# A change to a kernel

A Trainium2 kernel in raw Bass. Each change is traced through the code before it is run; then its result is given, and at the end why.

## The inputs

From the reference program:

~~~python
D_MODEL = 1024
BATCH = 1
SEQ = 1024
DEPTH = 1
CHUNK = 64
HEAD_DIM = 64
A_HEADS = 8
A_KV_HEADS = 2
A_GROUP = A_HEADS // A_KV_HEADS
WINDOW = 128
WINDOW_CHUNKS = WINDOW // CHUNK
BAND = WINDOW_CHUNKS * CHUNK
B_HEADS = 4
B_V_DIM = 2 * HEAD_DIM
Q_BLOCK = 128
A_Q = A_HEADS * HEAD_DIM
A_KV = A_KV_HEADS * HEAD_DIM
B_QK = B_HEADS * 2 * HEAD_DIM
B_V = B_HEADS * B_V_DIM
D_MIX = A_Q + B_V
D_IN = A_Q + 2 * A_KV + 2 * B_QK + B_V
SPLITS = [A_Q, A_Q + A_KV, A_Q + 2 * A_KV, A_Q + 2 * A_KV + B_QK, A_Q + 2 * A_KV + 2 * B_QK]
N_BUCKETS = 32
MAX_DISTANCE = 128
D_FF = 2816
CONV_WIDTH = 3
D_PLE = 256
NEG_INF = -1e30
EPS = 1e-6
kernel_name = 'hybrid_swa_sink_diffattn_convffn_block'
_drawn_inputs = setup_inputs
def setup_inputs(seed: int = 0) -> dict:
    key = jax.random.key(seed)
    ks = jax.random.split(key, 20)
    f32 = jnp.float32
    nrm = lambda k, shp, sc: jax.random.normal(k, shp, f32) * sc
    return {
        'x': nrm(ks[0], (BATCH, SEQ, D_MODEL), 1.0),
        'p': nrm(ks[1], (DEPTH, BATCH, SEQ, D_PLE), 1.0),
        'w_in': nrm(ks[2], (DEPTH, D_MODEL, D_IN), D_MODEL ** -0.5),
        'w_out': nrm(ks[3], (DEPTH, D_MIX, D_MODEL), D_MIX ** -0.5),
        'sinks': nrm(ks[4], (DEPTH, A_HEADS), 0.5),
        'lambda_q': nrm(ks[5], (DEPTH, 2, HEAD_DIM), 0.1),
        'lambda_k': nrm(ks[6], (DEPTH, 2, HEAD_DIM), 0.1),
        'subln_gain': 1.0 + nrm(ks[7], (DEPTH, B_V_DIM), 0.02),
        'rel_bias': nrm(ks[8], (N_BUCKETS, A_HEADS + B_HEADS), 0.5),
        'norm_mix': 1.0 + nrm(ks[9], (DEPTH, D_MODEL), 0.02),
        'norm_ffn': 1.0 + nrm(ks[10], (DEPTH, D_MODEL), 0.02),
        'norm_ple': 1.0 + nrm(ks[11], (DEPTH, D_MODEL), 0.02),
        'w_ffn_in': nrm(ks[12], (DEPTH, D_MODEL, 2 * D_FF), D_MODEL ** -0.5),
        'conv_w': nrm(ks[13], (DEPTH, CONV_WIDTH, D_FF), CONV_WIDTH ** -0.5),
        'conv_b': nrm(ks[14], (DEPTH, D_FF), 0.01),
        'w_ffn_out': nrm(ks[15], (DEPTH, D_FF, D_MODEL), D_FF ** -0.5),
        'w_ple': nrm(ks[16], (DEPTH, D_PLE, D_MODEL), D_PLE ** -0.5),
        'w_ple_gate': nrm(ks[17], (DEPTH, D_MODEL, D_MODEL), D_MODEL ** -0.5),
        'norm_final': 1.0 + nrm(ks[18], (D_MODEL,), 0.02),
    }
def setup_inputs(seed=0):
    import zlib
    import numpy as np
    out = dict(_drawn_inputs(seed))
    spreads = {}
    factors = {'sinks': 64.0,
     'subln_gain': 5.159,
     'norm_mix': 2.819,
     'norm_ffn': 4.352,
     'norm_ple': 64.0,
     'conv_b': 25.338,
     'norm_final': 8.444}
    for name, (base, spread) in spreads.items():
        noise = np.random.default_rng([zlib.crc32(name.encode()), seed]).standard_normal(out[name].shape)
        drawn = base * np.exp(spread * noise) if base else spread * noise
        out[name] = __import__('jax').numpy.asarray(drawn.astype(out[name].dtype))
    for name, factor in factors.items():
        out[name] = (out[name] * factor).astype(out[name].dtype)
    return out
~~~

## The kernel

This version passes the check below. Parts that the changes do not touch are left out, as marked.

~~~python
import math
from contextlib import ExitStack
import numpy as np
import concourse.bass as bass
from concourse import mybir
F32 = mybir.dt.float32
F32R = mybir.dt.float32r
ALU = mybir.AluOpType
ACT = mybir.ActivationFunctionType
AX = mybir.AxisListType
P = 128
D = 1024
SEQ = 1024
KD = D // P
NT = SEQ // P
CHUNK = 64
NCH = SEQ // CHUNK
HD = 64
AH, AKV, BH = 8, 2, 4
# ... lines 20 to 22 left out
DPLE = 256
KP = DPLE // P
# ... lines 25 to 29 left out
HALF = 512
# ... lines 31 to 36 left out
SPLIT3 = ((0, 0), (0, 1), (1, 0))
# ... lines 38 to 48 left out
def build(nc, x, p, w_in, w_out, sinks, lambda_q, lambda_k, subln_gain, rel_bias, norm_mix, norm_ffn,
# ... lines 50 to 61 left out
    first = ExitStack()
    act_t = sb(first, "act_t", [P, 2, KD, SEQ], F32R)
    first.close()
    act_f = sb(ctx, "act_f", [P, 2 * KD * SEQ])
    ident = sb(ctx, "ident", [P, P])
    cols = sb(ctx, "cols", [P, 4 * NF])
    stat = sb(ctx, "stat", [P, 64])
    ps = ctx.enter_context(nc.psum_tensor("ps", [P, 8, HALF], F32))
# ... lines 70 to 95 left out
    e_t = sb(attn, "e_t", [P, 2, 2, SEQ])
    a_t = sb(attn, "a_t", [P, 2, SEQ], F32R)
# ... lines 98 to 114 left out
    wbuf = sb(late, "wbuf", [P, 16 * D], F32R)
    xs = sb(late, "xs", [P, 2, D])
    g_ffn = sb(late, "g_ffn", [P, D])
    a_buf = sb(late, "a_buf", [P, D + 8])
    conv = sb(late, "conv", [P, D])
    gel = sb(late, "gel", [P, D])
# ... lines 121 to 124 left out
    hx = sb(other, "hx", [P, NT, D], F32R)
    wbuf_f = sb(other, "wbuf_f", [P, 16 * D])
# ... lines 127 to 129 left out
    def bits(ap):
        return ap.bitcast(F32)
    def wo(k, part):
        if k < 2:
            return act_t[:, part, 2 + k, :]
        at = {4: (0, 1), 5: (2, 3), 6: (4, 5), 2: (11, 12), 3: (13, 14), 7: (10, 15)}[k][part] * D
        return wbuf[:, at:at + D]
    HALF_X = slice(0, HALF), slice(HALF, SEQ)
# ... lines 138 to 167 left out
    NPROD = len(order)
    nth = {o: i for i, o in enumerate(order)}
    NQ = NF // 2
    NSTEP = 7 * NQ
# ... lines 172 to 188 left out
             ((0, 1), (1, 1)), ((1, 1), (1, 0)), ((1, 0),))
    added = np.cumsum([4 * len(x) for x in QUADS]).tolist()
# ... lines 191 to 198 stand in the diff
        return raw[:, s % 4 // 2, HALF_X[s % 2]]
    O_TILE = (0, 4, 1, 5, 2, 6, 3, 7)
    turn_no = {(1, 0): 1, (2, 0): 2, (3, 0): 3, (1, 1): 4, (4, 0): 5, (2, 1): 6, (3, 1): 7, (1, 2): 8, (4, 1): 9,
               (2, 2): 10, (3, 2): 11, (1, 3): 12, (4, 2): 13, (2, 3): 14, (3, 3): 15, (4, 3): 16}
# ... lines 203 to 214 stand in the diff
    a_scores a_logits a_exp a_probs a_turned a_thi a_tlo a_pv a_ohi a_olo
# ... lines 216 to 222 stand in the diff
    S = type("S", (), sems)
# ... lines 224 to 229 stand in the diff
    tiles = [[(KA0, P)]]
    for s in range(2):
# ... lines 232 to 236 left out
    NTILE = len(tiles)
    NUNIT = 2 * NTILE
    FIRST_UNITS = 7
    w_count = np.cumsum([16 * len(t) for t in tiles]).tolist()
    NA, NBS = 2 * NT, BH * NT
# ... lines 242 to 246 left out
    def turned_with(n):
# ... lines 248 to 250 left out
        return tuple(m for m in ms if 0 <= m < NBS)
    def y_bank(n, m):
# ... lines 253 to 270 stand in the diff
        hh, i = m // NT, m % NT
        if m < VIA_DRAM:
            return mst[:, m % 2, part, 0:P]
        return act_t[:, part, 4 + hh, i * P:(i + 1) * P]
# ... lines 275 to 278 left out
    def tile_dst(j, half, part):
        sl = slice(HALF * half, HALF * (half + 1))
# ... lines 281 to 299 left out
    def row(v, n):
        return bass.AP(v.tensor, v.offset, [[0, P], [1, n]])
    block = ctx.enter_context(nc.Block())
    @block.sync
    def _(sp):
# ... lines 305 to 324 left out
        def load_w(j):
            if j == 0:
                sp.wait_ge(S.wv_lo, 3)
            else:
                sp.wait_ge(S.w_lo, j)
            at = 0
            for c, n in tiles[j]:
                sp.dma_start(w_raw[:, :, at:at + n], w_in_v[:, :, c:c + n]).then_inc(S.w_loaded, 16)
                at += n
# ... lines 334 to 344 left out
        sp.wait_ge(S.tr0, NT)
# ... lines 346 to 353 left out
        for s in range(2):
            for g in range(2):
                for hh in range(2):
                    sp.dma_start(bias_a[HD * hh:HD * hh + HD, s, g, :],
# ... lines 358 to 369 stand in the diff
            if n % 4 == 0:
                load_w(6 + n // 4)
            if n == NA - 1:
                load_w(10)
        def mix_a_back(kt, done):
            g, st = kt // 2, kt % 2
            for l in range(2):
                for e in range(2):
                    at = P * (2 * g + e)
# ... lines 379 to 385 left out
        def residual(t):
            sp.dma_start(h[:, t, :], x[t * P:(t + 1) * P, :]).then_inc(x_again[t], 16)
        def load_wo(j):
            k = WO_ORDER[j]
# ... lines 390 to 395 stand in the diff
            if n in (0, 4):
                load_w(11 + n // 4)
            if n == 10:
                sp.wait_ge(S.a_pv, NA)
# ... lines 400 to 423 stand in the diff
                sp.wait_ge(S.s4, f - 1)
                sp.wait_ge(S.s3, f - 1)
            sp.dma_start(w_tile(f, 0).rearrange("p (k n) -> p k n", k=KD), w_fi[:, :, f * P:(f + 1) * P]
# ... lines 427 to 433 left out
        def store_u(f):
            q = f // 2
            sp.wait_ge(S.u_ready, f + 1)
            if f % 2 == 0:
                if q >= 1:
                    sp.wait_ge(S.u_st, 112 * q)
                sp.dma_start(u_ops[0, q], u_buf(f)[:, 0:HALF]).then_inc(S.u_st, 16)
            else:
                sp.wait_ge(S.u_st, 112 * q + 16)
                sp.dma_start(u_ops[1, q], u_buf(f)[:, 0:HALF]).then_inc(S.u_st, 16)
                sp.dma_start(u_ops[6, q], u_buf(f)[:, HALF:SEQ]).then_inc(S.u_st, 16)
                sp.wait_ge(S.su, 4 * q + 1)
# ... lines 446 to 472 left out
        def load_b(n, q):
# ... lines 474 to 476 left out
            half = n % 2 if n <= 2 else n - 3
# ... lines 478 to 495 left out
        sp.wait_ge(S.prod, nth[5, NF - 1] + 1)
# ... lines 497 to 500 left out
        for s in range(8, NSTEP):
# ... lines 502 to 505 left out
            if s == 9:
                sp.wait_ge(S.prod, nth[3, NF - 1] + 1)
# ... lines 508 to 511 left out
            if 10 <= s <= 13:
# ... lines 513 to 519 stand in the diff
                sp.wait_ge(S.u_st, 112 * NQ)
            for q in range(NQ):
                if s == 16 + 3 * q // 2:
# ... lines 523 to 531 stand in the diff
                    sp.wait_ge(S.op_lo, NPROD + 2 * 5 * NQ)
# ... lines 533 to 547 stand in the diff
        for t in range(NT):
            sp.wait_ge(x_again[t], 48)
        sp.wait_ge(S.u_st, 112 * NQ)
        sp.wait_ge(b_stored[0], 16 * (VIA_DRAM // 2))
        sp.wait_ge(b_stored[1], 16 * (VIA_DRAM // 2))
    @block.gpsimd
    def _(pool):
        nc.gpsimd.memset(ident[:, :], 0.0).then_inc(S.pool_self, 1)
# ... lines 556 to 621 left out
        def su(f):
# ... lines 623 to 668 left out
    def _(act):
        def copy(dst, src, done, scale=1.0):
            nc.scalar.activation(dst, src, ACT.Copy, scale=scale).then_inc(done, 1)
# ... lines 672 to 716 left out
        def unit_hi(u):
            j, half = u // 2, u % 2
            act.wait_ge(S.unit_done, u + 1)
            copy(tile_dst(j, half, 0), unit_src(u), S.unit_hi, unit_scale(j) or 1.0)
# ... lines 721 to 730 stand in the diff
                split_w(next_w[0])
                next_w[0] += 1
        def b_exps(n):
# ... lines 734 to 738 left out
            for m in range(2):
                at = HALF * (1 + 2 * m)
                act.wait_ge(S.b_max, 2 * n + m + 1)
                nc.scalar.activation(e_t[:, pr, m, 0:w], psf[:, at:at + w], ACT.Exp, scale=-1.0,
                                     bias=small[:, o + 2 + m:o + 3 + m],
                                     accum_out=small[:, o + 8 + m:o + 9 + m]).then_inc(S.b_exp, 1)
        def wo_hi(x):
            act.wait_ge(raw_loaded[x % 3], 16 * (x // 3 + 1))
            if x == 0:
                act.wait_ge(S.unit_done, NUNIT)
            if x == 2:
                act.wait_ge(S.b_scores, 2 * (NBS - NT))
            if x == 4:
                act.wait_ge(S.b_scores, 2 * NBS)
            if x == 5:
                act.wait_ge(S.b_pv, NBS)
# ... lines 755 to 759 left out
        for n in range(NA + 3):
            o = 32 * (n % 2)
            if n >= 3:
# ... lines 763 to 766 left out
                copy(mst_a[0:HD, 0, :], ps[0:HD, 6 + m % 2, :], S.a_ohi)
# ... lines 768 to 773 stand in the diff
                for j in range(4):
# ... lines 775 to 782 left out
        def pending_w(n):
            part = b_fill(n - 1) if n >= 1 else None
            if part is not None and part % 2 == 1:
                after_unit(FIRST_UNITS + part // 2)
        for n in range(NBS + 5):
            if 2 <= n <= NBS + 1:
                act.wait_ge(S.b_turned, n - 1)
            for m in turned_with(n - 1):
                act.wait_ge(S.b_yturned, turned_with(n - 1)[-1] + 1)
                if 2 <= m < VIA_DRAM:
                    act.wait_ge(b_stored[m % 2], 16 * (m // 2))
                if m == VIA_DRAM:
                    act.wait_ge(S.unit_done, NUNIT)
# ... lines 796 to 815 left out
            for x in WO_SPLITS.get(n, ()):
                wo_hi(x)
            if 2 <= n < NBS:
                b_exps(n)
# ... lines 820 to 825 stand in the diff
                square(o_t[:, :], sq_out, stat[:, 16 + 3 * (m % 2):17 + 3 * (m % 2)], S.b_sq)
        def op_hi(k):
            if k < 2:
                act.wait_ge(S.oproj, 1)
            elif k < RING:
                act.wait_ge(S.oproj, NT)
            else:
                act.wait_ge(S.prod, user(k - RING) + 1)
# ... lines 834 to 958 left out
        def wg_split(r):
            if r == 0:
# ... lines 961 to 970 stand in the diff
                act.wait_ge(S.tr2, t)
            square(h[:, t, :], xs[:, 0, :], stat[:, 56 + t % 2:57 + t % 2], S.sq2)
# ... lines 973 to 982 stand in the diff
                gelu(NF - 1)
            for k in fills_after(NPROD + s):
                op_hi(k)
            if r == 5 and 1 <= q <= KD:
# ... lines 987 to 991 left out
                ple_norm(1)
# ... lines 993 to 1000 stand in the diff
            if t >= 1 and t + 2 < NT:
                ple_norm(t + 2)
            if t >= 1:
                act.wait_ge(S.h_new, t)
                square(h[:, t - 1, :], conv[:, :], stat[:, 58 + t % 2:59 + t % 2], S.sq3)
            if t < NT:
# ... lines 1007 to 1013 stand in the diff
        self_n = [0]
# ... lines 1015 to 1018 left out
        def low(dst, src, hi, done, scale=None):
            if scale is None:
                ins = nc.vector.tensor_tensor(dst, src, hi.bitcast(F32), ALU.subtract)
            else:
                ins = nc.vector.scalar_tensor_tensor(out=dst, in0=src, scalar=scale, in1=hi.bitcast(F32),
                                                     op0=ALU.mult, op1=ALU.subtract)
            if done is not None:
                ins.then_inc(done, 1)
            return ins
        def mean_eps(src, dst, width, done):
            nc.vector.tensor_scalar(dst, src, 1.0 / width, EPS, ALU.mult, ALU.add).then_inc(done, 1)
# ... lines 1030 to 1036 left out
        def x_lo0(t):
            dve.wait_ge(S.xhi0, t + 1)
            b = 2 * (t % 2)
            sl = slice(t * P, (t + 1) * P)
# ... lines 1041 to 1070 left out
        for j in range(2):
            nc.vector.tensor_tensor(lqk[:, j], lqk[:, j], lqk[:, 2 + j], ALU.mult).then_inc(S.dve_self, 1)
# ... lines 1073 to 1076 left out
        for e in range(2):
            rows = slice(HD * e, HD * e + HD)
# ... lines 1079 to 1081 left out
        nc.vector.tensor_scalar(sinkt[:, 4:8], sinkt[:, 0:4], -1.0, None, ALU.mult).then_inc(S.consts_ready, 1)
        def unit_lo(u):
            j, half = u // 2, u % 2
            dve.wait_ge(S.unit_hi, u + 1)
            low(tile_dst(j, half, 1), unit_src(u), tile_dst(j, half, 0), S.unit_lo,
                unit_scale(j))
        split_w(1)
        for u in range(FIRST_UNITS):
# ... lines 1090 to 1095 stand in the diff
                split_w(next_w[0])
                next_w[0] += 1
# ... lines 1098 to 1108 left out
        def b_diffs(m):
# ... lines 1110 to 1112 left out
            dve.wait_ge(S.b_exp, 2 * m + 2)
# ... lines 1114 to 1120 left out
            nc.vector.scalar_tensor_tensor(out=e_t[:, q, 0, 0:w], in0=e_t[:, q, 1, 0:w],
                                           scalar=small[:, c + 2:c + 3], in1=e_t[:, q, 0, 0:w],
                                           op0=ALU.mult, op1=ALU.add).then_inc(S.b_diff, 1)
        def b_logits(n):
# ... lines 1125 to 1128 left out
            for m in range(2):
                at = HALF * (1 + 2 * m)
# ... lines 1131 to 1134 left out
                nc.vector.tensor_tensor_reduce(
                    out=near, in0=near, in1=bias_b[:, hb, 2 * P - nw:2 * P], scale=1.0,
                    scalar=small[:, o + m:o + m + 1] if w > nw else HIGHEST, op0=ALU.add, op1=ALU.min,
                    accum_out=small[:, o + 2 + m:o + 3 + m]).then_inc(S.b_max, 1)
        def wo_low(x):
# ... lines 1140 to 1149 stand in the diff
                after_unit(FIRST_UNITS + part // 2)
        for n in range(NA + 3):
# ... lines 1152 to 1197 left out
        def pending_w(n):
            part = b_fill(n - 1) if n >= 1 else None
            if part is not None and part % 2 == 1:
                after_unit(FIRST_UNITS + part // 2)
        for n in range(NBS + 5):
# ... lines 1203 to 1215 left out
            part = b_fill(n)
# ... lines 1217 to 1250 left out
        def x_lo(g, j):
# ... lines 1252 to 1254 left out
            if g <= 2:
                sl = slice((j + 4 * (g - 1)) * P, (j + 4 * (g - 1) + 1) * P)
                low(act_t[:, 1, :, sl], src.rearrange("p b (k n) -> p (b k) n", k=4), act_t[:, 0, :, sl], S.xlo1)
            elif g == 3:
                dst = hx[:, :, :].rearrange("p (u j) n -> p u j n", u=2)[:, :, j, :]
                low(dst[:, :, HALF:D], src, dst[:, :, 0:HALF], S.xlo1)
# ... lines 1261 to 1267 stand in the diff
                x_lo(1, 0)
            if i >= 3 and i % 2 == 1:
# ... lines 1270 to 1273 left out
            dve.wait_ge(S.oproj, i + 1)
            nc.vector.tensor_tensor(h[:, t, :], ps[:, b:b + 2, :].rearrange("p b n -> p (b n)"), h[:, t, :],
                                    ALU.add).then_inc(S.h_mid, 1)
# ... lines 1277 to 1279 left out
            nc.vector.scalar_tensor_tensor(out=xs[:, i % 2, :], in0=h[:, t, :], scalar=stat[:, 8 + i:9 + i],
                                           in1=g_ffn[:, :], op0=ALU.mult, op1=ALU.mult).then_inc(S.xs1_ready, 1)
# ... lines 1282 to 1346 left out
        def gated(f):
# ... lines 1348 to 1402 left out
        def h_adds(r, i0, i1):
            for i in range(i0, min(i1, 4 * len(QUADS[r]))):
                m, n = QUADS[r][i // 4]
                t = 4 * m + i % 4
                dve.wait_ge(S.prod, NPROD + NQ * (r + 1))
                if r == 0:
                    dve.wait_ge(x_again[t], 48)
                nc.vector.tensor_tensor(h[:, t, HALF_X[n]], ps[:, banks(r)[i % 4], :], h[:, t, HALF_X[n]], ALU.add
                                        ).then_inc(S.h_fin, 1)
        def ple_norm(t):
            dve.wait_ge(S.sq2, t + 1)
# ... lines 1414 to 1427 stand in the diff
                taps(NF - 1)
            if s == 2:
                gated(NF - 1)
# ... lines 1431 to 1438 left out
            if r == 5 and 1 <= q <= KD:
                dve.wait_ge(S.wg_hi, q)
# ... lines 1441 to 1446 left out
            if (r, q) == (6, 8):
# ... lines 1448 to 1464 stand in the diff
                ple_lo(t + 1)
            if t >= 1 and t + 2 < NT:
                ple_norm(t + 2)
            if t >= 1:
# ... lines 1469 to 1471 left out
                if m >= 1:
                    dve.wait_ge(S.o_stored, 16 * m)
                nc.vector.scalar_tensor_tensor(out=gel[:, :], in0=h[:, m, :], scalar=stat[:, 44 + m:45 + m],
                                               in1=g_fin, op0=ALU.mult, op1=ALU.mult).then_inc(S.o_ready, 1)
    @block.tensor
    def _(pe):
        def mm(dst, lhs, rhs, start, stop):
            return nc.tensor.matmul(dst, lhs, rhs, start=start, stop=stop)
# ... lines 1480 to 1516 left out
        for t in range(2, NT + 1):
# ... lines 1518 to 1524 left out
            if u >= 2:
                pe.wait_ge(S.vlo, u - 1)
            v_proj(u, (0, 1))
        def unit(u, part=None):
            j, half = u // 2, u % 2
            if part != 1:
                pe.wait_ge(S.w_lo, j + 1)
                if u == 0:
                    pe.wait_ge(S.xlo0, NT)
                if u < FIRST_UNITS:
                    if u >= 2:
                        pe.wait_ge(S.unit_lo, u - 1)
                else:
                    pe.wait_ge(S.unit_lo, u)
            for k in range(KD) if part is None else range(KD // 2 * part, KD // 2 * (part + 1)):
                for n, (a, b) in enumerate(SPLIT3):
                    ins = mm(ps[:, unit_bank(u), :], w_sl[:, j % 2, a, k, :],
                             act_t[:, b, k, HALF * half:HALF * (half + 1)],
                             k == 0 and n == 0, k == KD - 1 and n == 2)
# ... lines 1544 to 1568 stand in the diff
            w = P * (i + 1)
            if n == 0:
                pe.wait_ge(S.a_logits, NA)
            if i == 0:
# ... lines 1573 to 1578 stand in the diff
                    for m in range(2):
                        rows = slice(HD * m, HD * m + HD)
                        at = HALF * (1 + 2 * m)
# ... lines 1582 to 1585 left out
        for n in range(NA + 3):
            if n < NA:
# ... lines 1588 to 1590 left out
                if t == 0 and s == 1:
                    pe.wait_ge(S.unit_lo, 10)
                for c in range(2):
                    ch = 2 * t + c
                    k0 = first_key(n, c)
                    for m, (a, b) in enumerate(SPLIT3):
                        for g in range(2):
                            rows = slice(HD * g, HD * g + HD)
# ... lines 1599 to 1602 left out
            if n >= 3:
# ... lines 1604 to 1609 left out
                for g in range(2):
                    for c in range(2):
                        at = P * (2 * g + c)
# ... lines 1613 to 1633 left out
        def y_turn(n):
            for y in turned_with(n - 1):
                pe.wait_ge(S.b_ylo, y + 1)
            for y in turned_with(n):
                pe.wait_ge(S.b_y, y + 1)
                nc.tensor.transpose(y_bank(n, y), y_t[y % 2], ident[:, :]).then_inc(S.b_yturned, 1)
        for n in range(NBS + 2):
            if 2 <= n < NBS:
# ... lines 1642 to 1647 stand in the diff
                pe.wait_ge(S.b_tlo, n - 1)
            y_turn(n)
            if 1 <= n <= NBS:
# ... lines 1651 to 1669 left out
        def oproj(i, rows):
            t = O_TILE[i]
            for k in rows:
                if i <= 1:
# ... lines 1674 to 1679 stand in the diff
                                 wo(k, b)[:, HALF * half:HALF * (half + 1)],
# ... lines 1681 to 1702 stand in the diff
            return ins
        def x_turn(g, j):
# ... lines 1705 to 1710 left out
            elif g == 2:
                pe.wait_ge(S.t_tok, j + 1)
                turn4(t_tmp[1], b)
                turn4(xs[:, 1, HALF:D], b + 1).then_inc(S.tr1, 1)
# ... lines 1715 to 1813 left out
        def step(r, q):
            s = NQ * r + q
            if q == 0:
# ... lines 1817 to 1822 left out
                else:
                    pe.wait_ge(S.h_fin, added[r - 2])
            pe.wait_ge(S.op_lo, NPROD + 2 * s + 2)
            u, w = op(NPROD + 2 * s), op(NPROD + 2 * s + 1)
            for j in range(4):
                for z, (a, b) in enumerate(SPLIT3):
                    ins = mm(ps[:, banks(r)[j], :], u[:, a, j * P:(j + 1) * P], w[:, b, :],
                             q == 0 and z == 0, q == NQ - 1 and z == 2)
# ... lines 1831 to 1842 stand in the diff
                if (r, q) == (6, 4):
                    pe.wait_ge(S.h_fin, added[5])
                    ple_turn(0)
                if (r, q) == (6, 8):
# ... lines 1847 to 1863 stand in the diff
            if t + 2 < NT:
# ... lines 1865 to 1881 stand in the diff
def kernel(**inputs):
# ... lines 1883 to 1890 left out
        elif name not in ('rel_bias', 'norm_final'):
# ... lines 1892 to 1904 left out
~~~

## The check

Each version is built for the chip and then run in the instruction-level simulator with its race detector on. The run must end, and the outputs must be finite and agree with the reference within bounds. A version can fail by a data race, a semaphore race, a deadlock, NaN or inf, wrong values, a read of memory that it has not written, or a refusal by the build. The simulator fills memory that was never written with NaN and refuses most reads of bytes that still belong to an earlier tile. The race detector takes semaphore waits and drains, with what follows from them, as order. Queue order serves between TensorE's matmuls and transposes, except in the row-tile case below; on another engine it does not order a compute instruction's write after an earlier compute instruction's read, whatever the distance. It also counts as data races, when nothing orders them, two engines on one PSUM bank and 32-partition quadrant, reads included; two matmuls from different row tiles of one tiling mode into one bank and quadrant; and two Pool instructions in which different Q7 cores both read or both write the same 16 partitions, the cores being counted from each operand's start partition. A wait on an engine's compute instruction covers its earlier compute instructions. Most reads of SBUF or PSUM bytes last written under another tensor's name are refused, padding included.

## Change 1, to the kernel above

~~~diff
--- before.py
+++ after.py
@@ -191,8 +191,8 @@
     group_bank = ((0, 1, 2, 7), (3, 4, 5, 6))
     def wg_raw(r):
         return act_f[:, (KD + r) * SEQ:(KD + r + 1) * SEQ]
-    def wp_raw(k):
-        return wbuf_f[:, (6 + KP + k) * D:(7 + KP + k) * D]
+    def pw_buf(t):
+        return wbuf_f[:, (8 + t % 2) * D:(9 + t % 2) * D]
     def banks(r):
         return group_bank[r % 2]
     def u_raw(s):
@@ -203,12 +203,40 @@
     def turn_bank(g, j):
         return 4 if turn_no[g, j] % 2 else 6
     ut = wbuf[:, 10 * D:14 * D].rearrange("p (s l n) -> p s l n", s=2, l=2)
-    pt = wbuf[:, 14 * D:15 * D].rearrange("p (s l n) -> p s l n", s=2, l=2)
-    wp = wbuf[:, 6 * D:10 * D].rearrange("p (l k n) -> p l k n", l=2, k=KP)
     g_ple, g_fin = g_ffn, raw[:, 2, :]
-    p_in = xs[:, 1, :].rearrange("p (s n) -> p s n", s=2)
     u_ops = nc.dram_tensor("u_ops", (7, NQ, P, HALF), F32).ap()
     h_mem = nc.dram_tensor("h_mem", (NT, P, D), F32).ap()
+    NITEM = 2 * NT // 2
+    NPU = 2 * NT
+    pw_ops = nc.dram_tensor("pw_ops", (NITEM, P, D), F32).ap()
+    pw_mem = nc.dram_tensor("pw_mem", (NT, P, D), F32).ap()
+    p_all = e_t[:, 0].rearrange("p m (t n) -> p (m t) n", n=DPLE)
+    wp_all = e_t[:, 1]
+    def items_stored(eng):
+        for e in range(2):
+            eng.wait_ge(pw_st[e], 16 * (NITEM // 2))
+    def item_bank(i):
+        return ps[:, 2 + i // 2, :]
+    def item_src(i):
+        return item_bank(i) if i % 2 == 0 else wp_all[:, i // 4, HALF * (i // 2 % 2):HALF * (i // 2 % 2 + 1)]
+    def item_dst(i, part):
+        return a_t[:, i % 2, HALF * part:HALF * (part + 1)]
+    P_AT = {21: 1, 22: 1, 23: 1, 24: 3, 25: 2, 26: 2, 27: 2, 28: 1, 29: 1, 30: 1, 31: 1}
+    def p_units(n):
+        first = sum(c for b, c in P_AT.items() if b < n)
+        return range(first, first + P_AT.get(n, 0))
+    def p_bank(u):
+        at = [p_units(n).index(u) for n in P_AT if u in p_units(n)][0]
+        return 2 * at
+    def pt(t, part, k):
+        at = HALF * part + DPLE * (t % 2) + P * k
+        return act_t[:, t // 2 % 2, 4, at:at + P]
+    def wp(part, k, half):
+        return hx[:, 2 * part + k, HALF * half:HALF * (half + 1)]
+    def gate_bank(t):
+        return ps[:, 3:5, :] if t % 2 else ps[:, 5:7, :]
+    def p_stage(u):
+        return act_f[:, 5 * SEQ + HALF * (u % 2):5 * SEQ + HALF * (u % 2 + 1)]
     names = """a_stored ident_ready cols_in cols_t onehot_in brow_t brow_ready brow_out bias_in consts_in
     consts_ready consts_scaled gain_in sq0 ms0 pow0 xs0_ready tr0 xhi0 xlo0 wv_hi wv_lo vproj vhi vlo vshift
     w_loaded w_hi w_lo unit_done unit_hi unit_lo
@@ -216,7 +244,7 @@
     b_scores b_max b_exp b_diff b_turned b_thi b_tlo b_pv b_part b_sum b_sq b_y b_yturned b_yhi b_ylo
     wo_hi wo_lo mix_c mix_45 mix_23 c_done c_added oproj h_mid sq1 ms1 pow1 xs1_ready tr1 xhi1 xlo1 gffn_in
     t_tok t3_tok op_hi op_lo prod s1 s2 s3 s4 p1_out u2 u4 tap0 c11 c12 c21 c22 conv_done gelu_done
-    u_ready su u_st pad_zero t_low h_fin wp_in wg_hi wg_lo gple_in gfin_in sq2 ms2 pow2 xs2_ready tr2 xhi2 xlo2 gate_done pp_done
+    u_ready su u_st t_low h_fin wg_hi wg_lo wp_back p_unit p_out sq2 ms2 pow2 xs2_ready tr2 xhi2 xlo2 gate_done
     sig_done gated h_new sq3 ms3 pow3 o_ready o_stored dve_self act_self pool_self""".split()
     for n in names:
         sem(n)
@@ -224,6 +252,7 @@
     def ring(name, n):
         return [ctx.enter_context(nc.semaphore(f"{name}{k}")) for k in range(n)]
     x_loaded, wv_loaded, p_loaded = ring("x_loaded", 4), ring("wv_loaded", NF // 2), ring("p_loaded", 2)
+    pw_st, p_st = ring("pw_st", 2), ring("p_st", 2)
     raw_loaded = ring("raw_loaded", 3)
     b_stored = ring("b_stored", 2)
     x_again = ring("x_again", NT)
@@ -253,18 +282,12 @@
         at = 5 * HALF + P * ((n - 1) % NT + 1 if n <= NBS else 0) + P * (m - turned_with(n)[0])
         return psf[:, at:at + P]
     C_ROWS = 2
-    C_FROM = 22
     VIA_DRAM = 2 * NT
+    C_AT = (0, 2, 5, 8, 11, 16)
+    C_TILE = (4, 5, 6, 7, 0, 1, 2, 3)
     def c_units(n):
-        if n < C_FROM:
-            return ()
-        if n < NBS:
-            return (n - C_FROM,)
-        first = NBS - C_FROM + 2 * (n - NBS)
-        return tuple(c for c in (first, first + 1) if c < 2 * NT)
-    def c_bank(c):
-        return c % 2 if c > NBS - C_FROM else 0
-    O_ROWS = (4, 5, 6, 2, 3, 7)
+        return range(C_AT[n - NBS], C_AT[n - NBS + 1]) if n >= NBS else ()
+    O_ROWS = (4, 5, 6, 7, 2, 3)
     WO_ORDER = (0, 1) + O_ROWS
     WO_SPLITS = {20: (0,), 21: (1,), 25: (2,), 26: (3,), NBS + 1: (4,), NBS + 2: (5,), NBS + 3: (6,), NBS + 4: (7,)}
     def mix_dst(m, part):
@@ -358,12 +381,22 @@
                                  bass.AP(bias_rows.tensor, (4 * g + 2 * s + hh) * pitch + REL0 - HD,
                                          [[NREL - 1, HD], [1, P]])).then_inc(S.bias_in, 16)
         sp.dma_start(g_sub[:, :], row(subln_gain, P)).then_inc(S.bias_in, 16)
+        sp.dma_start(p_all, p.rearrange("(t q) n -> q t n", q=P)).then_inc(p_loaded[0], 16)
+        sp.dma_start(wp_all, w_ple.rearrange("(k q) n -> q k n", q=P)).then_inc(p_loaded[1], 16)
         sp.wait_ge(S.vlo, NT)
         sp.wait_ge(S.vhi, NT)
         sp.dma_start(bits(v_a[HD:P, NT:2 * NT]), bits(v_a[0:HD, 0:NT])).then_inc(S.vshift, 16)
         sp.dma_start(bits(v_a[0:HD, NT + 1:2 * NT]), bits(v_a[HD:P, 0:NT - 1])).then_inc(S.vshift, 16)
-        for j in range(3, 6):
-            load_w(j)
+        def item_store(i):
+            sp.wait_ge(S.xlo0, NT + i + 1)
+            sp.dma_start(pw_ops[i], bits(a_t[:, i % 2, :])).then_inc(pw_st[i % 2], 16)
+        load_w(3)
+        for i in range(4):
+            item_store(i)
+        load_w(4)
+        for i in range(4, NITEM):
+            item_store(i)
+        load_w(5)
         for n in range(NA):
             sp.wait_ge(S.a_olo, n + 1)
             sp.dma_start(mix_a[n], bits(mst_a[0:HD])).then_inc(S.a_stored, 16)
@@ -390,6 +423,14 @@
             if j >= 3:
                 sp.wait_ge(S.wo_lo, j - 2)
             sp.dma_start(raw[:, j % 3, :], w_out[k * P:(k + 1) * P, :]).then_inc(raw_loaded[j % 3], 16)
+        def load_pt(pair):
+            items_stored(sp)
+            if pair >= 2:
+                sp.wait_ge(S.p_unit, 4 * (pair - 1))
+            sp.dma_start(bits(act_t[:, pair % 2, 4, :]), pw_ops[2 * pair]).then_inc(p_loaded[pair % 2], 16)
+        def p_store(u):
+            sp.wait_ge(S.p_out, u + 1)
+            sp.dma_start(pw_mem[u // 2][:, HALF_X[u % 2]], p_stage(u)).then_inc(p_st[u % 2], 16)
         for n in range(VIA_DRAM):
             sp.wait_ge(S.b_ylo, n + 1)
             sp.dma_start(mix_b[n], bits(mst[:, n % 2])).then_inc(b_stored[n % 2], 16)
@@ -400,24 +441,44 @@
                 sp.wait_ge(S.a_stored, 16 * NA)
                 for j in range(3):
                     load_wo(j)
+            if n == 13:
+                sp.wait_ge(S.w_lo, NTILE)
+                items_stored(sp)
+                for i in range(1, NITEM, 2):
+                    k, half = i // 4, i // 2 % 2
+                    for l in range(2):
+                        sp.dma_start(bits(wp(l, k, half)), pw_ops[i][:, HALF_X[l]]).then_inc(S.wp_back, 16)
         sp.wait_ge(S.unit_done, NUNIT)
+        load_pt(0)
+        load_pt(1)
         mix_a_back(0, S.mix_c)
         mix_a_back(1, S.mix_c)
-        sp.wait_ge(S.w_lo, NTILE)
+        for t in range(4, NT):
+            residual(t)
+        load_wo(3)
+        load_wo(4)
+        for u in range(NPU):
+            p_store(u)
+            if u == 3:
+                load_pt(2)
+            if u == 7:
+                load_pt(3)
+                load_wo(5)
+            if u == 9:
+                load_wo(6)
+        sp.wait_ge(S.p_unit, NPU)
         residual(0)
-        residual(1)
-        sp.wait_ge(b_stored[0], 16 * (VIA_DRAM // 2))
-        sp.wait_ge(b_stored[1], 16 * (VIA_DRAM // 2))
+        for e in range(2):
+            sp.wait_ge(b_stored[e], 16 * (VIA_DRAM // 2))
+            sp.wait_ge(p_st[e], 16 * (NPU // 2))
         mix_b_back(0, S.mix_45)
         mix_b_back(1, S.mix_45)
-        for t in range(2, NT):
+        for t in range(1, 4):
             residual(t)
-        for j in range(3, KD - 1):
-            load_wo(j)
+        load_wo(KD - 1)
         sp.wait_ge(S.c_done, 2 * NT)
         mix_a_back(2, S.mix_23)
         mix_a_back(3, S.mix_23)
-        load_wo(KD - 1)
         sp.dma_start(g_ffn[:, :], row(norm_ffn, D)).then_inc(S.gffn_in, 16)
         def load_a(f):
             if f >= 2:
@@ -513,7 +574,7 @@
                 load_b(3, s - 6)
             if s == 13:
                 store_u(NF - 1)
-                sp.dma_start(g_ple[:, :], row(norm_ple, D)).then_inc(S.gple_in, 16)
+                sp.dma_start(g_ple[:, :], row(norm_ple, D)).then_inc(S.gain_in, 16)
             if 14 <= s <= 16:
                 load_b(3, s - 6)
             if s == 16:
@@ -523,9 +584,7 @@
                     load_b(4, q)
                     load_b(2, q)
             if s == 36:
-                for t in range(2):
-                    sp.dma_start(p_in[:, t, 0:DPLE], p[t * P:(t + 1) * P, :]).then_inc(p_loaded[t % 2], 16)
-                sp.dma_start(g_fin, row(norm_final, D)).then_inc(S.gfin_in, 16)
+                sp.dma_start(g_fin, row(norm_final, D)).then_inc(S.gain_in, 16)
             if s >= 5 * NQ + 4 and s < 5 * NQ + 4 + KD:
                 r = s - 5 * NQ - 4
                 if r == 0:
@@ -533,15 +592,14 @@
                     sp.wait_ge(S.t_low, 4 * NQ)
                 sp.dma_start(wg_raw(r), w_ple_gate[r * P:(r + 1) * P, :]).then_inc(wv_loaded[r], 16)
         sp.wait_ge(S.op_lo, NPROD + 2 * (6 * NQ + 8))
-        for k in range(KP):
-            sp.dma_start(wp_raw(k), w_ple[k * P:(k + 1) * P, :]).then_inc(S.wp_in, 16)
-        for t in range(2, NT):
-            sp.wait_ge(S.tr2, t - 1)
-            sp.dma_start(p_in[:, t % 2, 0:DPLE], p[t * P:(t + 1) * P, :]).then_inc(p_loaded[t % 2], 16)
-            if t >= 4:
-                sp.wait_ge(S.o_ready, t - 3)
-                sp.dma_start(out[(t - 4) * P:(t - 3) * P, :], gel[:, :]).then_inc(S.o_stored, 16)
-        for t in range(NT - 4, NT):
+        def load_pw(t):
+            sp.dma_start(pw_buf(t), pw_mem[t]).then_inc(p_loaded[t % 2], 16)
+        load_pw(0)
+        load_pw(1)
+        for t in range(NT):
+            if t + 2 < NT:
+                sp.wait_ge(S.gated, t + 1)
+                load_pw(t + 2)
             sp.wait_ge(S.o_ready, t + 1)
             sp.dma_start(out[t * P:(t + 1) * P, :], gel[:, :]).then_inc(S.o_stored, 16)
         sp.wait_ge(S.o_stored, 16 * NT)
@@ -721,10 +779,21 @@
         split_w(1)
         act.wait_ge(S.consts_ready, 1)
         nc.scalar.activation(lamt[:, 2:4], lamt[:, 0:2], ACT.Exp).then_inc(S.act_self, 1)
+        def item_hi(i):
+            if i % 2 == 0:
+                act.wait_ge(S.tr0, NT + i // 2 + 1)
+            else:
+                act.wait_ge(p_loaded[1], 16)
+            if i >= 2:
+                act.wait_ge(pw_st[i % 2], 16 * (i // 2))
+            copy(item_dst(i, 0), item_src(i), S.xhi0)
         for u in range(FIRST_UNITS):
             unit_hi(u)
             if u % 2 == 1:
                 split_w((u + 3) // 2)
+            if 2 <= u < 6:
+                item_hi(2 * u - 4)
+                item_hi(2 * u - 3)
         next_w = [5]
         def after_unit(u):
             if u % 2 == 1 and next_w[0] < NTILE:
@@ -768,6 +837,8 @@
             if 2 <= n <= NA + 1:
                 m = n - 2
                 act.wait_ge(S.a_turned, m + 1)
+                if m == 0:
+                    items_stored(act)
                 copy(a_t[:, 0, 0:HALF], ps[:, 5, :], S.a_thi)
             if n < NA:
                 act.wait_ge(S.a_logits, n + 1)
@@ -820,6 +891,11 @@
             part = b_fill(n)
             if part is not None and part % 2 == 1:
                 unit_hi(FIRST_UNITS + part // 2)
+            for u in p_units(n):
+                act.wait_ge(S.p_unit, u + 1)
+                if u >= 2:
+                    act.wait_ge(p_st[u % 2], 16 * (u // 2))
+                copy(p_stage(u), ps[:, p_bank(u), :], S.p_out)
             if 3 <= n <= NBS + 2:
                 m = n - 3
                 act.wait_ge(S.b_sum, m + 1)
@@ -961,10 +1037,6 @@
                 act.wait_ge(S.t_low, 4 * NQ)
             blk_there(act, r, 5)
             copy(act_t[:, 0, r, :], wg_raw(r), S.wg_hi)
-        def wp_split(k):
-            act.wait_ge(S.wp_in, 16 * KP)
-            act.wait_ge(S.prod, NPROD + NSTEP)
-            copy(wp[:, 0, k, :], wp_raw(k), S.wg_hi)
         def ple_norm(t):
             act.wait_ge(S.h_fin, added[3] + t + 1 if t < 4 else added[5] + t - 3)
             if t >= 1:
@@ -973,10 +1045,9 @@
         def ple_hi(t):
             act.wait_ge(S.tr2, t + 1)
             if t >= 2:
-                act.wait_ge(S.pp_done, t - 1)
+                act.wait_ge(S.gate_done, t - 1)
             b = 3 if t < 2 else 0
-            nc.scalar.activation(ut[:, t % 2, 0, :], ps[:, b:b + 2, :].rearrange("p b n -> p (b n)"), ACT.Copy)
-            copy(pt[:, t % 2, 0, :], ps[:, 5 if t < 2 else 2, 0:DPLE], S.xhi2)
+            copy(ut[:, t % 2, 0, :], ps[:, b:b + 2, :].rearrange("p b n -> p (b n)"), S.xhi2)
         for s in range(NSTEP):
             r, q = s // NQ, s % NQ
             if s == 1:
@@ -993,8 +1064,6 @@
             if (r, q) == (6, 8):
                 ple_hi(1)
                 ple_norm(2)
-        for k in range(KP):
-            wp_split(k)
         for t in range(NT + 1):
             if 2 <= t + 1 < NT:
                 ple_hi(t + 1)
@@ -1007,7 +1076,7 @@
                 act.wait_ge(S.gate_done, t + 1)
                 if t >= 1:
                     act.wait_ge(S.sq3, t)
-                nc.scalar.activation(conv[:, :], ps[:, 3:5, :].rearrange("p b n -> p (b n)"), ACT.Sigmoid
+                nc.scalar.activation(conv[:, :], gate_bank(t).rearrange("p b n -> p (b n)"), ACT.Sigmoid
                                      ).then_inc(S.sig_done, 1)
     @block.vector
     def _(dve):
@@ -1090,6 +1159,10 @@
             unit_lo(u)
             if u % 2 == 1:
                 split_w((u + 3) // 2)
+            if 2 <= u < 6:
+                for i in (2 * u - 4, 2 * u - 3):
+                    dve.wait_ge(S.xhi0, NT + i + 1)
+                    low(item_dst(i, 1), item_src(i), item_dst(i, 0), S.xlo0)
         next_w = [5]
         def after_unit(u):
             if u % 2 == 1 and next_w[0] < NTILE:
@@ -1140,10 +1213,10 @@
             dve.wait_ge(S.wo_hi, x + 1)
             low(wo(WO_ORDER[x], 1), raw[:, x % 3, :], wo(WO_ORDER[x], 0), S.wo_lo)
         def c_add(c):
-            sl = slice(HALF * (c % 2), HALF * (c % 2 + 1))
-            dve.wait_ge(x_again[c // 2], 16)
+            t, sl = C_TILE[c // 2], HALF_X[c % 2]
+            dve.wait_ge(x_again[t], 16)
             dve.wait_ge(S.c_done, c + 1)
-            nc.vector.tensor_tensor(h[:, c // 2, sl], ps[:, c_bank(c), :], h[:, c // 2, sl], ALU.add).then_inc(S.c_added, 1)
+            nc.vector.tensor_tensor(h[:, t, sl], ps[:, c % 2, :], h[:, t, sl], ALU.add).then_inc(S.c_added, 1)
         def fill_lo(part):
             if part is not None and part % 2 == 1:
                 unit_lo(FIRST_UNITS + part // 2)
@@ -1261,7 +1334,7 @@
             else:
                 low(t4x[:, j, HALF:D], ps[:, b, :], t4x[:, j, 0:HALF], S.xlo1)
         dve.wait_ge(S.gffn_in, 16)
-        nc.vector.memset(a_buf[:, 0:2], 0.0).then_inc(S.pad_zero, 1)
+        nc.vector.memset(a_buf[:, 0:2], 0.0)
         for i in range(NT):
             t, j, b = O_TILE[i], i // 2, 2 * (i % 2)
             if i == 2:
@@ -1414,14 +1487,13 @@
             mean_eps(stat[:, 56 + t % 2:57 + t % 2], stat[:, 20 + t:21 + t], D, S.ms2)
             dve.wait_ge(S.pow2, t + 1)
             if t == 0:
-                dve.wait_ge(S.gple_in, 16)
+                dve.wait_ge(S.gain_in, 48)
             nc.vector.scalar_tensor_tensor(out=xs[:, 0, :], in0=h[:, t, :], scalar=stat[:, 28 + t:29 + t],
                                            in1=g_ple[:, :], op0=ALU.mult, op1=ALU.mult).then_inc(S.xs2_ready, 1)
         def ple_lo(t):
             dve.wait_ge(S.xhi2, t + 1)
             b = 3 if t < 2 else 0
-            low(ut[:, t % 2, 1, :], ps[:, b:b + 2, :].rearrange("p b n -> p (b n)"), ut[:, t % 2, 0, :], None)
-            low(pt[:, t % 2, 1, :], ps[:, 5 if t < 2 else 2, 0:DPLE], pt[:, t % 2, 0, :], S.xlo2)
+            low(ut[:, t % 2, 1, :], ps[:, b:b + 2, :].rearrange("p b n -> p (b n)"), ut[:, t % 2, 0, :], S.xlo2)
         for s in range(NSTEP):
             r, q = s // NQ, s % NQ
             if s == 1:
@@ -1448,17 +1520,12 @@
                 ple_lo(1)
                 ple_norm(2)
         h_adds(6, 0, 4)
-        for k in range(KP):
-            dve.wait_ge(S.wg_hi, KD + k + 1)
-            low(wp[:, 1, k, :], wp_raw(k), wp[:, 0, k, :], S.wg_lo)
-        dve.wait_ge(S.gfin_in, 16)
         for t in range(NT + 1):
             if t >= 1:
                 m = t - 1
                 dve.wait_ge(S.sig_done, m + 1)
-                dve.wait_ge(S.pp_done, m + 1)
-                nc.vector.tensor_tensor(conv[:, :], ps[:, 5:7, :].rearrange("p b n -> p (b n)"), conv[:, :],
-                                        ALU.mult).then_inc(S.gated, 1)
+                dve.wait_ge(p_loaded[m % 2], 16 * (4 + m // 2))
+                nc.vector.tensor_tensor(conv[:, :], pw_buf(m), conv[:, :], ALU.mult).then_inc(S.gated, 1)
                 dve.wait_ge(S.gated, m + 1)
                 nc.vector.tensor_tensor(h[:, m, :], conv[:, :], h[:, m, :], ALU.add).then_inc(S.h_new, 1)
             if 2 <= t + 1 < NT:
@@ -1544,25 +1611,47 @@
             if part != 0:
                 ins.then_inc(S.unit_done, 1)
         def c_unit(c):
-            t, half = c // 2, c % 2
+            t, half = C_TILE[c // 2], c % 2
             if c == 0:
                 pe.wait_ge(S.wo_lo, C_ROWS)
                 pe.wait_ge(S.mix_c, 16 * 4 * C_ROWS)
-                pe.wait_ge(S.unit_lo, NUNIT)
-            elif c == NBS - C_FROM + 1:
+                pe.wait_ge(S.p_out, NPU)
+            elif c == 1:
                 pe.wait_ge(S.b_exp, 2 * NBS)
             else:
-                pe.wait_ge(S.c_added, c - 1 if c_bank(c - 1) != c_bank(c) else c)
+                pe.wait_ge(S.c_added, c - 1)
             for k in range(C_ROWS):
                 for n, (a, b) in enumerate(SPLIT3):
-                    ins = mm(ps[:, c_bank(c), :], act_t[:, a, k, t * P:(t + 1) * P],
+                    ins = mm(ps[:, c % 2, :], act_t[:, a, k, t * P:(t + 1) * P],
                              wo(k, b)[:, HALF * half:HALF * (half + 1)], k == 0 and n == 0, k == C_ROWS - 1 and n == 2)
             ins.then_inc(S.c_done, 1)
+        def p_unit(u):
+            t, half = u // 2, u % 2
+            if u == 0:
+                pe.wait_ge(S.wp_back, 16 * NITEM)
+                pe.wait_ge(S.unit_lo, NUNIT)
+            if u % 4 == 0:
+                pe.wait_ge(p_loaded[t // 2 % 2], 16 * (t // 4 + 2))
+            if u >= 1:
+                pe.wait_ge(S.p_out, max(v for v in range(u) if p_bank(v) == p_bank(u) or v == 0) + 1)
+            for k in range(KP):
+                for n, (a, b) in enumerate(SPLIT3):
+                    ins = mm(ps[:, p_bank(u), :], pt(t, a, k), wp(b, k, half), k == 0 and n == 0, k == KP - 1 and n == 2)
+            ins.then_inc(S.p_unit, 1)
         def a_out(m, g, c):
             return ps[0:HD, 6 + m % 2, 2 * P * g:2 * P * (g + 1)].rearrange("d (e c q) -> d e c q", e=2, c=2)[:, :, c, :]
         for u in range(FIRST_UNITS):
             unit(u)
-        pe.wait_ge(S.vlo, NT)
+            if 2 <= u < 6:
+                pe.wait_ge(p_loaded[0], 16)
+                pe.wait_ge(S.vlo, NT)
+                for e in range(2):
+                    for k in range(KP):
+                        at = DPLE * e + P * k
+                        ins = nc.tensor.transpose(item_bank(2 * u - 4)[:, at:at + P],
+                                                  p_all[:, 2 * (u - 2) + e, k * P:(k + 1) * P], ident[:, :])
+                ins.then_inc(S.tr0, 1)
+        pe.wait_ge(S.xlo0, NT + NITEM)
         pe.wait_ge(S.unit_lo, 6)
         def b_score(n):
             hb, i = n // NT, n % NT
@@ -1573,6 +1662,8 @@
                 pe.wait_ge(S.unit_lo, 14 + 4 * hb)
             if n >= 1:
                 pe.wait_ge(S.b_exp, 2 * n)
+            if n == 28:
+                pe.wait_ge(S.p_out, p_units(n)[0])
             for kc in range(0, w, HALF):
                 ke = min(w, kc + HALF)
                 for z, (a, b) in enumerate(SPLIT3):
@@ -1642,6 +1733,8 @@
                 b_score(n)
             if b_fill(n) is not None:
                 unit(FIRST_UNITS + b_fill(n) // 2, b_fill(n) % 2)
+            for u in p_units(n):
+                p_unit(u)
             for c in c_units(n):
                 c_unit(c)
             if 2 <= n <= NBS + 1:
@@ -1674,6 +1767,8 @@
                     pe.wait_ge(S.wo_lo, WO_ORDER.index(k) + 1)
                     if k == 2:
                         pe.wait_ge(S.mix_23, 16 * 8)
+                    if k == 4:
+                        pe.wait_ge(S.mix_45, 16 * 4)
                 for n, (a, b) in enumerate(SPLIT3):
                     for half in range(2):
                         ins = mm(ps[:, 2 * (i % 2) + half, :], act_t[:, a, k, t * P:(t + 1) * P],
@@ -1681,22 +1776,20 @@
                                  k == O_ROWS[0] and n == 0, k == O_ROWS[-1] and n == 2)
             if rows[-1] == O_ROWS[-1]:
                 ins.then_inc(S.oproj, 1)
-        for c in c_units(NBS + 2):
-            c_unit(c)
-        pe.wait_ge(S.mix_45, 16 * 4)
-        pe.wait_ge(S.b_exp, 2 * NBS)
+        for n in (2, 3, 4):
+            for c in c_units(NBS + n):
+                c_unit(c)
+            if n < 4:
+                y_turn(NBS + n)
         oproj(1, O_ROWS[:2])
-        y_turn(NBS + 2)
+        pe.wait_ge(S.b_ylo, 3 * NT)
+        oproj(1, O_ROWS[2:3])
+        pe.wait_ge(S.b_ylo, NBS)
+        oproj(1, O_ROWS[3:4])
         pe.wait_ge(S.c_added, 2 * NT)
-        oproj(0, O_ROWS[:2])
-        y_turn(NBS + 3)
-        pe.wait_ge(S.b_ylo, 3 * NT)
-        for rows in (O_ROWS[2:3], O_ROWS[3:5]):
-            oproj(0, rows)
-            oproj(1, rows)
-        pe.wait_ge(S.b_ylo, NBS)
-        oproj(0, O_ROWS[5:])
-        oproj(1, O_ROWS[5:])
+        oproj(0, O_ROWS[:4])
+        oproj(0, O_ROWS[4:])
+        oproj(1, O_ROWS[4:])
         def turn4(src, bank):
             for k in range(4):
                 ins = nc.tensor.transpose(ps[:, bank, k * P:(k + 1) * P], src[:, k * P:(k + 1) * P], ident[:, :])
@@ -1831,12 +1924,8 @@
             ins.then_inc(S.prod, 1)
         def ple_turn(t):
             pe.wait_ge(S.xs2_ready, t + 1)
-            pe.wait_ge(p_loaded[t % 2], 16 * (t // 2 + 1))
             if t >= 1:
                 pe.wait_ge(S.xlo2, t)
-            for k in range(KP):
-                nc.tensor.transpose(ps[:, 5 if t < 2 else 2, k * P:(k + 1) * P], p_in[:, t % 2, k * P:(k + 1) * P],
-                                    ident[:, :])
             turn8(xs[:, 0, :], 3 if t < 2 else 0, S.tr2)
         for r in range(7):
             for q in range(NQ):
@@ -1847,17 +1936,15 @@
                     ple_turn(1)
                 step(r, q)
         for t in range(NT):
-            pe.wait_ge(S.xlo2, min(t + 1, NT))
-            if t == 0:
-                pe.wait_ge(S.xlo2, 2)
-            if t >= 1:
-                pe.wait_ge(S.sig_done, t)
+            pe.wait_ge(S.xlo2, t + 1)
+            if t >= 2:
+                pe.wait_ge(S.sig_done, t - 1)
             for k in range(KD):
                 if t == 0:
                     pe.wait_ge(S.wg_lo, k + 1)
                 for n, (a, b) in enumerate(SPLIT3):
                     for half in range(2):
-                        ins = mm(ps[:, 3 + half, :], ut[:, t % 2, a, k * P:(k + 1) * P],
+                        ins = mm(gate_bank(t)[:, half, :], ut[:, t % 2, a, k * P:(k + 1) * P],
                                  act_t[:, b, k, HALF * half:HALF * (half + 1)],
                                  k == 0 and n == 0, k == KD - 1 and n == 2)
             ins.then_inc(S.gate_done, 1)
@@ -1865,17 +1952,6 @@
                 if t == 0:
                     pe.wait_ge(S.h_fin, added[6])
                 ple_turn(t + 2)
-            if t == 0:
-                pe.wait_ge(S.wg_lo, KD + KP)
-            if t >= 1:
-                pe.wait_ge(S.gated, t)
-            for k in range(KP):
-                for n, (a, b) in enumerate(SPLIT3):
-                    for half in range(2):
-                        ins = mm(ps[:, 5 + half, :], pt[:, t % 2, a, k * P:(k + 1) * P],
-                                 wp[:, b, k, HALF * half:HALF * (half + 1)],
-                                 k == 0 and n == 0, k == KP - 1 and n == 2)
-            ins.then_inc(S.pp_done, 1)
     ctx.close()
 _INS = ['x', 'p', 'w_in', 'w_out', 'sinks', 'lambda_q', 'lambda_k', 'subln_gain', 'rel_bias', 'norm_mix',
         'norm_ffn', 'norm_ple', 'w_ffn_in', 'conv_w', 'conv_b', 'w_ffn_out', 'w_ple', 'w_ple_gate', 'norm_final']
~~~

### Trace

1. Hunks in order.
   - Helpers: `pw_buf` (slots 8 and 9 of `wbuf_f`) replaces `wp_raw`. `p_all`/`wp_all` lie in `e_t`, items in `a_t` and banks 2-5, `wp` in `hx`, `p_stage` in `act_f`; `pw_ops` and `pw_mem` are DRAM.
   - Semaphores: `pad_zero`, `wp_in`, `gple_in`, `gfin_in`, `pp_done` go; `wp_back`, `p_unit`, `p_out` and rings `pw_st`, `p_st` come.
   - Schedule: `C_AT`, `C_TILE`, `O_ROWS`, and so `WO_ORDER`.
   - SP: item stores, `load_pt`, `p_store`, reordered residuals and `load_wo`, gains on `gain_in`, `load_pw`.
   - ACT: `item_hi`, p copies, smaller `ple_hi`, `gate_bank`. DVE: item lows, `c_add` tiles, the `pw_buf` product.
   - PE: item transposes, `p_unit`, C units, output projection order, gate loop.

2. Items. `NITEM` is 8. Even i=0,2,4,6 use banks 2,3,4,5 at units u=2..5; odd items read `wp_all`. PE transposes `p_all[:, 2*(u-2)+e]` after `p_loaded[0]` 16 and `vlo` NT, and `tr0` reaches NT+1..NT+4; ACT waits for exactly `NT + i // 2 + 1`. DVE waits `xhi0` NT+i+1. The two `a_t` halves are recycled by `pw_st[i % 2]` at 16*(i//2): i=2 needs 16, i=7 needs 48. These match.

3. Does SP's interleaving deadlock? `load_w(3)` needs `w_lo` 3, supplied by split 2 at u=1. Stores 0-3 need the items of u=2 and u=3. `load_w(4)` needs split 3, which DVE does at u=3. Items 4,5 at u=4 need stores 2,3, already issued; split 4 follows at u=5. Could `vlo` NT lie after DVE's unit loop? The old SP waited for `vlo` NT before `load_w(3)`, which feeds split 3 inside that loop, so the lows come earlier. No cycle.

4. Does attention overwrite `e_t` or `a_t` too early? ACT's queue does not order a write after its own earlier read. The printed chain is `pe.wait_ge(S.xlo0, NT + NITEM)` before the A scores, then logits on DVE, then `act.wait_ge(S.a_logits, n + 1)`. That covers item reads of `e_t` by PE, ACT and DVE. For `a_t`, `items_stored(act)` precedes the first `a_thi` copy. What occupied `e_t`'s bytes before the p load is left out.

5. Layout through DRAM. Even item 2*pair has hi at 0:512 and lo at 512:1024, tile e at 256e, chunk k at 128k. `pt` reads `HALF * part + DPLE * (t % 2) + P * k` in `act_t[:, t // 2 % 2, 4]`: the same map. Odd items give k=i//4, half=i//2%2, and `wp_back` puts part l into `wp(l, k, half)`; eight DMAs make 128 = 16*NITEM. What `hx` overlays is left out; the printed guard is `w_lo` NTILE.

6. `p_loaded` counts. `p_all` and `wp_all` give 16 each; pairs 0 and 1 give 32 each, pairs 2 and 3 give 48 each. `p_unit` waits 16*(t//4+2): u=0 and u=4 for 32, u=8 and u=12 for 48. Then `load_pw(0)` gives 64 and DVE waits 16*(4+m//2): 64 for m=0, 112 for m=6. Each later load follows the consumer of the earlier one, so no partial count can satisfy a wait. Pair 2 overwrites pair 0's slot after `p_unit` 4, pair 3 overwrites pair 1's after 8.

7. PSUM of p units. `P_AT` sums to 16. Block 24 uses banks 0,2,4; blocks 25-27 use 0,2; the others bank 0. B scores use banks 1-2 and 3-4, but for n=24..27 the width is 128..512, so only banks 1 and 3. Before n=24's units, `b_score(24)` has waited `b_exp` 48, so block 23's readers are done. At n=28 the width is 640 and bank 2 is wanted; the added wait is `p_out` >= `p_units(28)[0]` = 12, exactly units 0-11. Bank 0 from projection units closes on `unit_lo` NUNIT.

8. Can PE stall for ever at n=21? `p_unit(0)` needs `load_pt(0)`, which follows SP's store loop and so `b_ylo` 16. The final `y_turn(NBS + 3)` for y 31 indicates a lag of four, so y 15 is turned near n=19 and split near n=20, before this wait. ACT's `wo_hi(0)` at n=20 already needs all units, so `unit_done` is reachable.

9. SP in blocks 21-31. `load_wo(4)` needs `wo_lo` 2 (split at n=21). `load_wo(5)` after p store 7 needs `wo_lo` 3 (n=25, the block that issues u=7). `load_wo(6)` after store 9 needs `wo_lo` 4 (n=26). ACT's `wo_hi` precedes its p copies in a block, so nothing waits backward.

10. `p_stage` shares bytes with `act_t[:, 0, 5]`, and p input with kt 4. Units have finished reading when either is written. `mix_b_back` comes after `p_unit` 16 and both `p_st` at 128, so the reads are over.

11. C units. Blocks 32..36 take 0-1, 2-4, 5-7, 8-10, 11-15. c=0 waits `p_out` 16 for bank 0, c=1 `b_exp` 64 for bank 1, later ones `c_added` c-1, the previous use of that bank. c=4 needs the add of c=2 within block 33. The DVE call site is left out; its loop to index 36 holds the whole of `C_AT`. `c_add` waits for the new tile's `x_again`, and tiles 4-7 are loaded first.

12. Output projection. Group 1 uses banks 2-3 after the c=1 wait; group 0 waits `c_added` 16. Row 4 waits `mix_45` 64, row 6 `b_ylo` 24, row 7 32, row 2 `mix_23` 128. `load_wo(7)` now precedes SP's `c_done` wait, and `wo_lo` 5 comes from block 33, so it does not block. Split x=5 now writes slots 10 and 15 (k=7) under the `b_pv` NBS wait that formerly guarded 11 and 12; what those slots alias is left out. This remains a risk.

13. Tail. Gate t=0 uses banks 5-6 and t=1 banks 3-4 after `xlo2` 2, so turned tiles 0 and 1 have left 3-4. t=2 returns to 5-6 after `sig_done` 1. `ple_turn(2)` uses banks 0-1 after `h_fin` added[6]. `ut` is recycled by `gate_done` t-1. `pw_buf` is DMA-written and read as `wbuf_f`, in the old `wp_raw` slots with the same `op_lo` wait, and reloads follow `gated`. The product has legal SBUF operands starting at partition 0.

14. Gains: one earlier norm gain, g_ple and g_fin make 48, which DVE awaits in full; g_fin is issued at s=36, before the gate phase. No printed line waits for a removed semaphore, and the net change is two semaphores.

15. No printed line fails. The riskiest new access is the p units' use of bank 2 beside block 28's wide score, closed by `pe.wait_ge(S.p_out, p_units(n)[0])`. Should the version fail, a race on an unseen alias (`hx`, slots 10 and 15, early residuals) is likeliest. The forecast is a pass.

Verdict before the run: it passes the check (chance of passing: 69 in 100).

### Result

The version passed the check. It also gave the right result on a Trainium2 chip.

## Why change 1 passed

A near version failed with a semaphore race:

~~~text
SemaphoreRace: Activation (I-1932) waits for semaphore $200 pw_st >= 16, which can be met by SP (I-120) (incremented it to 16) and also by SP (I-122) (incremented it to 32): on hardware the wait may pass after either.
~~~

From that version to this one (the hunks that bear on the fault; 5 others are left out):

~~~diff
--- before.py
+++ after.py
@@ -250,5 +253,5 @@
         return [ctx.enter_context(nc.semaphore(f"{name}{k}")) for k in range(n)]
     x_loaded, wv_loaded, p_loaded = ring("x_loaded", 4), ring("wv_loaded", NF // 2), ring("p_loaded", 2)
-    p_st = ring("p_st", 2)
+    pw_st, p_st = ring("pw_st", 2), ring("p_st", 2)
     raw_loaded = ring("raw_loaded", 3)
     b_stored = ring("b_stored", 2)
@@ -387,5 +390,5 @@
         def item_store(i):
             sp.wait_ge(S.xlo0, NT + i + 1)
-            sp.dma_start(pw_ops[i], bits(a_t[:, i % 2, :])).then_inc(S.pw_st, 16)
+            sp.dma_start(pw_ops[i], bits(a_t[:, i % 2, :])).then_inc(pw_st[i % 2], 16)
         load_w(3)
         for i in range(4):
@@ -783,5 +786,5 @@
                 act.wait_ge(p_loaded[1], 16)
             if i >= 2:
-                act.wait_ge(S.pw_st, 16 * (i - 1))
+                act.wait_ge(pw_st[i % 2], 16 * (i // 2))
             copy(item_dst(i, 0), item_src(i), S.xhi0)
         for u in range(FIRST_UNITS):
~~~

The easiest place to break is the reuse of the two `a_t` slots by the eight items. Slot i % 2 may be rewritten only after its store to `pw_ops` has read it, and the stores of two neighbouring items can be in flight together.

In the near version both stores raised one `pw_st`, and `item_hi` waited for `16 * (i - 1)`. Item 2 thus waited for 16. The message shows that wait met by SP's increment to 16 and also by the one to 32; likely these are the stores of items 0 and 1. The message gives the rule. The Trainium skill's DMA page gives the ground: a DMA's engines finish independently, so two in-flight DMAs on one semaphore can fill the count before the first is complete.

Now `.then_inc(pw_st[i % 2], 16)` pairs with `act.wait_ge(pw_st[i % 2], 16 * (i // 2))`. Store i waits for `S.xlo0` at NT + i + 1, which needs `item_hi(i)`, which has waited for store i - 2. So each ring semaphore has one store in flight: item 2 waits for 16 from store 0 alone, item 7 for 48 after stores 1, 3 and 5. The passing run shows no race here. How often the shared count would corrupt `pw_ops` on a chip is not run.

The trace in hindsight. Step 2 decided it, in part: its counts for `pw_st[i % 2]`, from 16 at i=2 to 48 at i=7, are right. It did not say why the stores use two semaphores, though step 6 made that argument for `p_loaded`. Step 15 called the bank 2 wait at block 28 the riskiest point; that wait is sound at 12, but the near run broke at the item stores.

Step 8's lag of four rested on the unprinted `turned_with`. Steps 4, 5, 11, 12 and 14 leaned on left-out lines: what held `e_t` and `hx` before, the DVE call site, slots 10 and 15, and the earlier gain load. The pass settles these doubts for the checker.

To carry over. When a change stores alternating slots to DRAM by DMA and waits to reuse a slot, check that every increment of the semaphore that the wait does not count is ordered after the wait or after the increments it counts; one semaphore per slot, with each store ordered after the previous one on it, makes the count name a single store.
